# A change to a kernel

A Trainium2 kernel in raw Bass. Each change is traced through the code before it is run; then its result is given, and at the end why.

## The inputs

From the reference program:

~~~python
D_MODEL = 1024
BATCH = 1
SEQ = 512
DEPTH = 1
DEC_BATCH = 1
DEC_SEQ = 512
PAST_LEN = 128
GRID_W = 64
ROPE_THETA = 10000.0
Q_BLOCK = 128
RMS_EPS = 1e-6
GQA_HEADS = 8
GQA_KV_HEADS = 2
GQA_HEAD_DIM = 64
MLA_HEADS = 8
MLA_Q_LORA = 256
MLA_KV_LORA = 128
MLA_NOPE = 64
MLA_ROPE = 32
MLA_V = 64
D_GQA_OUT = GQA_HEADS * GQA_HEAD_DIM
D_MLA_OUT = MLA_HEADS * MLA_V
D_MIX = D_GQA_OUT + D_MLA_OUT
IN_SPLITS = (
    GQA_HEADS * GQA_HEAD_DIM,
    GQA_KV_HEADS * GQA_HEAD_DIM,
    GQA_KV_HEADS * GQA_HEAD_DIM,
    MLA_Q_LORA,
    MLA_KV_LORA,
    MLA_ROPE,
)
D_IN = sum(IN_SPLITS)
N_EXPERTS = 16
CAPACITY_FACTOR = 2
D_FF_EXPERT = 1024
kernel_name = "hybrid_gqa_mla_ec_moe_encoder"
_drawn_inputs = setup_inputs
def setup_inputs(seed: int = 0) -> dict:
    key = jax.random.key(seed)
    ks = jax.random.split(key, 24)
    f32 = jnp.float32
    def nrm(k, shape, fan_in):
        return jax.random.normal(k, shape, f32) * (fan_in ** -0.5)
    def gain(k, n):
        return 1.0 + 0.02 * jax.random.normal(k, (n,), f32)
    return {
        'x_prompt': jax.random.normal(ks[0], (BATCH, SEQ, D_MODEL), f32),
        'x_sample': jax.random.normal(ks[1], (DEC_BATCH, DEC_SEQ, D_MODEL), f32),
        'norm_attn': gain(ks[2], D_MODEL),
        'w_in': nrm(ks[3], (D_MODEL, D_IN), D_MODEL),
        'gqa_q_norm': gain(ks[4], GQA_HEAD_DIM),
        'gqa_k_norm': gain(ks[5], GQA_HEAD_DIM),
        'mla_q_a_norm': gain(ks[6], MLA_Q_LORA),
        'mla_w_uq': nrm(ks[7], (MLA_Q_LORA, MLA_HEADS * (MLA_NOPE + MLA_ROPE)), MLA_Q_LORA),
        'mla_q_nope_norm': gain(ks[8], MLA_NOPE),
        'mla_q_pe_norm': gain(ks[9], MLA_ROPE),
        'mla_kv_a_norm': gain(ks[10], MLA_KV_LORA),
        'mla_w_ukv': nrm(ks[11], (MLA_KV_LORA, MLA_HEADS * (MLA_NOPE + MLA_V)), MLA_KV_LORA),
        'mla_k_nope_norm': gain(ks[12], MLA_NOPE),
        'mla_k_pe_norm': gain(ks[13], MLA_ROPE),
        'out_norm_a': gain(ks[14], D_GQA_OUT),
        'out_norm_b': gain(ks[15], D_MLA_OUT),
        'w_o': nrm(ks[16], (D_MIX, D_MODEL), D_MIX),
        'norm_ffn': gain(ks[17], D_MODEL),
        'w_router': nrm(ks[18], (D_MODEL, N_EXPERTS), D_MODEL),
        'w_gate': nrm(ks[19], (N_EXPERTS, D_MODEL, D_FF_EXPERT), D_MODEL),
        'w_up': nrm(ks[20], (N_EXPERTS, D_MODEL, D_FF_EXPERT), D_MODEL),
        'w_down': nrm(ks[21], (N_EXPERTS, D_FF_EXPERT, D_MODEL), D_FF_EXPERT),
    }
def setup_inputs(seed=0):
    import zlib
    import numpy as np
    out = dict(_drawn_inputs(seed))
    spreads = {}
    factors = {'gqa_q_norm': 4.338,
     'gqa_k_norm': 3.893,
     'mla_q_a_norm': 3.763,
     'mla_q_nope_norm': 4.543,
     'mla_q_pe_norm': 6.606,
     'mla_k_nope_norm': 4.623,
     'mla_k_pe_norm': 7.026,
     'out_norm_a': 4.165,
     'out_norm_b': 4.308,
     'norm_ffn': 4.272}
    for name, (base, spread) in spreads.items():
        noise = np.random.default_rng([zlib.crc32(name.encode()), seed]).standard_normal(out[name].shape)
        drawn = base * np.exp(spread * noise) if base else spread * noise
        out[name] = __import__('jax').numpy.asarray(drawn.astype(out[name].dtype))
    for name, factor in factors.items():
        out[name] = (out[name] * factor).astype(out[name].dtype)
    return out
~~~

## The kernel

This version passes the check below. Parts that the changes do not touch are left out, as marked.

~~~python
from contextlib import ExitStack
import numpy as np
import concourse.bass as bass
from concourse import mybir
F32 = mybir.dt.float32
F32R = mybir.dt.float32r
U32 = mybir.dt.uint32
ALU = mybir.AluOpType
ACT = mybir.ActivationFunctionType
AX = mybir.AxisListType
P = 128
BANK = 512
EPS = 1e-6
SETS, SEQ, D = 2, 512, 1024
GRID_W, ROPE_THETA = 64, 10000.0
TS = SEQ // P
T = SETS * TS
KD = D // P
QH, KVH, HD = 8, 2, 64
MH, Q_LORA, KV_LORA, NOPE, PE_D, VD = 8, 256, 128, 64, 32, 64
QK = NOPE + PE_D
C_K = QH * HD
C_V = C_K + KVH * HD
C_CQ = C_V + KVH * HD
C_CKV = C_CQ + Q_LORA
C_KPE = C_CKV + KV_LORA
D_IN = C_KPE + PE_D
UQ = MH * QK
UKV = MH * (NOPE + VD)
KB = NOPE + PE_D + VD
HEADS = QH + MH
GROUP = QH // KVH
O_PARTS = [(0, QH), (QH, QH + MH // 2), (QH + MH // 2, HEADS)]
EXPERTS, FF = 16, 1024
# ... lines 35 to 40 left out
G_ATTN, G_QA, G_KVA, G_OUT, G_QN, G_KN, G_ROWS = 0, 8, 10, 11, 19, 20, 21
# ... lines 42 to 44 left out
def rotary_tables():
    out = []
    for rot in (HD, PE_D):
        half = rot // 2
        inv = (ROPE_THETA ** (-np.arange(0, half, 2, dtype=np.float32) / half)).astype(np.float32)
        row = np.repeat(np.arange(SEQ // GRID_W, dtype=np.float32), GRID_W)
# ... lines 51 to 71 left out
class Steps:
    def __init__(self, engine, sem):
        self.engine, self.sem, self.n = engine, sem, 0
    def did(self, instruction):
        instruction.then_inc(self.sem, 1)
        self.n += 1
    def wait(self):
        self.engine.wait_ge(self.sem, self.n)
def build(nc, a, out):
# ... lines 81 to 89 left out
    with ExitStack() as ctx:
        sb = lambda name, shape, dt=F32: ctx.enter_context(nc.sbuf_tensor(name, shape, dt))
        ps = ctx.enter_context(nc.psum_tensor("ps", [P, 8, BANK], F32))
# ... lines 93 to 97 left out
        k["gq"] = sb("gq", [P, TS, 2, HD])
        k["gk"] = sb("gk", [P, TS, 2, HD])
        k["gqp"] = sb("gqp", [P, TS, 2, PE_D])
        k["gkp"] = sb("gkp", [P, TS, 2, PE_D])
        k["gcol"] = sb("gcol", [P, G_ROWS])
# ... lines 103 to 117 left out
        rows = Map(arena)
        pj = rows("pj", [P, TS, D_IN])
        q_rows = rows("q_rows", [P, TS, MH, QK])
        kv_rows = rows("kv_rows", [P, TS, MH, KB])
# ... lines 122 to 185 left out
        wo = {}
# ... lines 187 to 229 left out
        o_stored = ctx.enter_context(nc.semaphore("o_stored"))
        wo_loaded = ctx.enter_context(nc.semaphore("wo_loaded"))
# ... lines 232 to 235 left out
def project(phase, a, x_dram, k, tp, w, att, pj, q_rows, kv_rows, w_raw, uq_raw, ukv_raw, ps, banks, pj_dram, q_dram, kv_dram):
    x, xhi, xlo, chi, clo, sq, ra, small = (tp[n] for n in ("x", "xhi", "xlo", "chi", "clo", "sq", "ra", "small"))
    sqk, sqq = tp["sqk"], tp["sqq"]
    heads = QH + KVH
    LAST = T - 1
# ... lines 241 to 243 left out
    ssk, rsk = small[:, 48:48 + MH], small[:, 56:56 + MH]
    ssb, rsb = small[:, 64:64 + 2 * MH], small[:, 80:80 + 2 * MH]
# ... lines 246 to 250 left out
    rows_ready, mla_ready = sem("rows_ready"), sem("mla_ready")
# ... lines 252 to 255 left out
    whi_done, wlo_done = sem("whi_done"), sem("wlo_done")
    ssx_done, rx_done = sem("ssx_done"), sem("rx_done")
    xt_ready, xhi_done, xlo_done = sem("xt_ready"), sem("xhi_done"), sem("xlo_done")
    lat_done, lat_squared, proj_done, row_copied, row_squared = (
        sem(n) for n in ("lat_done", "lat_squared", "proj_done", "row_copied", "row_squared"))
# ... lines 261 to 263 left out
    ukv_done, kv_done = sem("ukv_done"), sem("kv_done")
    stat_l, stat_a, stat_k, stat_b = sem("stat_l"), sem("stat_a"), sem("stat_k"), sem("stat_b")
    rl_done, ra_done, rk_done, rb_done = sem("rl_done"), sem("ra_done"), sem("rk_done"), sem("rb_done")
# ... lines 267 to 269 left out
    def sync_program(sp):
# ... lines 271 to 273 left out
        for row, name, n in ((G_ATTN, "norm_attn", D), (G_QA, "mla_q_a_norm", Q_LORA),
                             (G_KVA, "mla_kv_a_norm", KV_LORA), (G_OUT, "out_norm_a", C_K),
                             (G_OUT + C_K // P, "out_norm_b", MH * VD)):
            sp.dma_start(tp["grow"][row:row + n // P, :], a[name].rearrange("(r c) -> r c", c=P)).then_inc(gains_loaded, 16)
        for row, name in ((G_QN, "mla_q_nope_norm"), (G_KN, "mla_k_nope_norm")):
            sp.dma_start(tp["grow"][row:row + 1, 0:NOPE], a[name].rearrange("(r c) -> r c", r=1)).then_inc(gains_loaded, 16)
# ... lines 280 to 286 left out
        for t in range(2, T):
# ... lines 288 to 291 left out
            if u >= 0:
                sp.wait_ge(rows_ready, u + 1)
                sp.dma_start(pj_dram[:, u, :], pj[:, u, 0:C_CQ]).then_inc(pj_stored[u], 16)
                sp.wait_ge(mla_ready, u + 1)
                sp.dma_start(q_dram[:, u, :], q_rows[:, u].rearrange("p h c -> p (h c)")).then_inc(mla_stored[u], 16)
                sp.dma_start(kv_dram[:, u, :], kv_rows[:, u].rearrange("p h c -> p (h c)")).then_inc(mla_stored[u], 16)
# ... lines 298 to 304 left out
        sp.wait_ge(proj_done, T)
        sp.dma_start(qB[:].rearrange("p t h c -> p t (h c)"), q_dram).then_inc(mla_back, 16)
        sp.dma_start(kvB[:].rearrange("p t h c -> p t (h c)"), kv_dram).then_inc(mla_back, 16)
    def gpsimd_program(pool):
        steps = Steps(pool, psteps)
# ... lines 310 to 312 left out
        steps.wait()
# ... lines 314 to 322 left out
        def inverse_root(dst, src, scale, done):
            steps.did(pool.tensor_scalar(src, src, scale, EPS, ALU.mult, ALU.add))
            steps.wait()
            pool.tensor_tensor(dst, src, k["minus_half"][:, 0:src.shape[1]], ALU.pow).then_inc(done, 1)
        def mean(src, at):
            steps.did(pool.tensor_tensor(src, src, k["invn"][:, at:at + src.shape[1]], ALU.mult))
            steps.wait()
# ... lines 330 to 339 left out
        def query_roots(u):
            pool.wait_ge(stat_b, u + 1)
            mean(ssb, STATS)
            inverse_root(rsb, ssb, 1.0, rb_done)
        def key_roots(u):
            pool.wait_ge(stat_k, u + 1)
            inverse_root(rsk, ssk, 1.0 / NOPE, rk_done)
        x_root(0)
        x_root(1)
# ... lines 349 to 356 stand in the diff
            if t >= 1:
                key_roots(t - 1)
                if t + 1 < T:
                    x_root(t + 1)
        row_roots(LAST)
        return query_roots, key_roots
    def tensor_program(pe):
# ... lines 364 to 366 left out
        def x_transposes(t):
            pe.wait_ge(x_loaded[t % 2], 16 * (t // 2 + 1))
            if t:
                pe.wait_ge(xlo_done, 2 * t)
# ... lines 371 to 384 left out
        def queries(u):
            pe.wait_ge(clo_done, u + 1)
            if u:
                pe.wait_ge(kv_done, 3 * u)
            for n in range(2):
                dst = u_ps[:, n * BANK:n * BANK + half]
                for i in range(2):
                    for lhs, rhs in ((chi, "uqhi"), (chi, "uqlo"), (clo, "uqhi")):
                        last = pe.matmul(dst, lhs[:, i, :], w[rhs][:, i, n * half:(n + 1) * half],
                                         start=(i == 0 and rhs == "uqhi" and lhs is chi), stop=(i == 1 and lhs is clo))
            last.then_inc(uq_done, 1)
        def keys_values(u):
# ... lines 397 to 410 left out
        def project_latents(t):
            pe.wait_ge(xlo_done, 2 * t + 2)
# ... lines 413 to 418 left out
            for c in range(KD):
                chunk(t, c, groups[1])
        def project_keys_values(t):
# ... lines 422 to 427 stand in the diff
                x_transposes(1)
            if c % 4 == 0:
                pe.wait_ge(xlo_done, c // 4 + 1)
            pe.wait_ge(wlo_done, c + 1)
            latent = chunk(0, c, groups[0])
            if c == KD - 1:
                latent.then_inc(lat_done, 1)
# ... lines 435 to 446 stand in the diff
            else:
                keys_values(t - 1)
                if t + 1 < T:
# ... lines 450 to 458 stand in the diff
            for i in range(KD):
                act.wait_ge(w_loaded[i], 16)
# ... lines 461 to 466 stand in the diff
                               scale=k["gcol"][:, G_QA + i:G_QA + i + 1]).then_inc(whi_done, 1)
            act.activation(w["ukvhi"][:], ukv_raw[:], ACT.Copy, scale=k["gcol"][:, G_KVA:G_KVA + 1]).then_inc(whi_done, 1)
        def x_high(t):
            act.wait_ge(x_loaded[t % 2], 16 * (t // 2 + 1))
            for b in range(2):
                act.wait_ge(xt_ready, 2 * t + b + 1)
                if t >= 2 and b == 0:
                    act.wait_ge(proj_done, t - 1)
                act.activation(xhi[t % 2][:, 4 * b:4 * b + 4, :], xt_ps[b].rearrange("p (a c) -> p a c", a=4),
                               ACT.Copy).then_inc(xhi_done, 1)
# ... lines 477 to 482 left out
        def latent_rows(t):
            act.wait_ge(lat_done, t + 1)
            act.wait_ge(rx_done, t + 1)
# ... lines 486 to 492 stand in the diff
            act.wait_ge(lat_copied, t + 1)
            act.activation(sq[:, C_CQ:D_IN], pj[:, t % TS, C_CQ:D_IN], ACT.Square).then_inc(lat_squared, 1)
        def latents_high(u):
# ... lines 496 to 498 left out
            act.activation(chi[:], c_ps.rearrange("p (a c) -> p a c", a=3), ACT.Copy).then_inc(chi_done, 1)
        def queries(u):
            act.wait_ge(uq_done, u + 1)
            if u >= TS:
                act.wait_ge(mla_stored[u - TS], 32)
            act.activation(q_rows[:, u % TS].rearrange("p (n h) c -> p n (h c)", n=2),
                           ps[:, 6:8, 0:half], ACT.Copy).then_inc(q_copied, 1)
            if u:
                act.wait_ge(stat_b, u)
            act.activation(sqq[:].rearrange("p (n c) -> p n c", n=2), ps[:, 6:8, 0:half], ACT.Square).then_inc(q_copied, 1)
        def rows(t):
            act.wait_ge(proj_done, t + 1)
            act.wait_ge(ssx_done, min(t + 2, T))
            act.wait_ge(stat_a, t)
            act.activation(pj[:, t % TS, 0:C_CQ], row_ps, ACT.Copy, scale=rx[:, t:t + 1]).then_inc(row_copied, 1)
            act.wait_ge(row_copied, t + 1)
            act.activation(sq[:, 0:C_V], pj[:, t % TS, 0:C_V], ACT.Square).then_inc(row_squared, 1)
        def keys_values(u):
            act.wait_ge(ukv_done, u + 1)
            nope = u_ps.rearrange("p (h c) -> p h c", h=MH)[:, :, 0:NOPE]
            value = u_ps.rearrange("p (h c) -> p h c", h=MH)[:, :, NOPE:NOPE + VD]
            if u:
                act.wait_ge(stat_k, u)
            act.activation(sqk[:].rearrange("p (h c) -> p h c", h=MH), nope, ACT.Square).then_inc(kv_done, 1)
            act.activation(kv_rows[:, u % TS, :, 0:NOPE], nope, ACT.Copy).then_inc(kv_done, 1)
            act.activation(kv_rows[:, u % TS, :, QK:KB], value, ACT.Copy).then_inc(kv_done, 1)
# ... lines 525 to 530 stand in the diff
            latent_rows(t)
            if t == 1:
                latents_high(0)
                x_high(2)
                queries(0)
                keys_values(0)
            else:
                keys_values(t - 1)
# ... lines 539 to 547 stand in the diff
            return col.unsqueeze(2).to_broadcast([P, n, m])
        def rotate(rows_ap, heads, rot, tab_ap, tmp):
            v = rows_ap.rearrange("p h (a b q) -> p h a b q", a=2, b=2)
            tv = tmp.rearrange("p (h a b q) -> p h a b q", h=heads, a=2, b=2)
            sin = tab_ap[:, 1, :].rearrange("p (a b q) -> p a b q", a=2, b=2)
            for b in range(2):
                for i in range(2):
                    steps.did(dve.tensor_tensor(tv[:, :, i, b, :], v[:, :, i, 1 - b, :],
                                                sin[:, i, b, :].unsqueeze(1).to_broadcast([P, heads, rot // 4]), ALU.mult))
            steps.wait()
            steps.did(dve.tensor_tensor(rows_ap, rows_ap, tab_ap[:, 0, :].unsqueeze(1).to_broadcast([P, heads, rot]), ALU.mult))
            steps.wait()
            return dve.tensor_tensor(rows_ap, rows_ap, tmp.rearrange("p (h c) -> p h c", h=heads), ALU.add)
        def split_weights():
            for i in range(KD):
                gain = k["gcol"][:, G_ATTN + i:G_ATTN + i + 1]
                dve.wait_ge(whi_done, 2 * i + 1)
                dve.scalar_tensor_tensor(out=w["latlo"][:, i, :], in0=w_raw[:, i, C_CQ:D_IN], scalar=gain,
                                         in1=w["lathi"][:, i, :].bitcast(F32), op0=ALU.mult, op1=ALU.subtract)
# ... lines 567 to 572 stand in the diff
                                         in1=w["uqhi"][:, i, :].bitcast(F32), op0=ALU.mult, op1=ALU.subtract).then_inc(wlo_done, 1)
            dve.wait_ge(whi_done, 2 * KD + 3)
            dve.scalar_tensor_tensor(out=w["ukvlo"][:], in0=ukv_raw[:], scalar=k["gcol"][:, G_KVA:G_KVA + 1],
                                     in1=w["ukvhi"][:].bitcast(F32), op0=ALU.mult, op1=ALU.subtract).then_inc(wlo_done, 1)
        def tables():
            dve.wait_ge(tables_loaded, 5 * 16)
            at = 0
            for name, rot, c0 in (("gq", HD, 0), ("gk", HD, 0), ("gqp", PE_D, 2 * HD), ("gkp", PE_D, 2 * HD)):
# ... lines 581 to 591 left out
            steps.wait()
        dve.wait_ge(gt_ready, 1)
        dve.tensor_copy(k["gcol"][:], ps[:, 5, 0:G_ROWS]).then_inc(gcol_ready, 1)
        dve.wait_ge(gcol_ready, 1)
        dve.tensor_scalar(k["gcol"][:, G_QN:G_QN + 1], k["gcol"][:, G_QN:G_QN + 1], float(QK) ** -0.5, None,
                          ALU.mult).then_inc(gcol_ready, 1)
        def x_low(t):
            for b in range(2):
                dve.wait_ge(xhi_done, 2 * t + b + 1)
                cols = slice(4 * b, 4 * b + 4)
                dve.tensor_tensor(xlo[t % 2][:, cols, :], xt_ps[b].rearrange("p (a c) -> p a c", a=4),
                                  xhi[t % 2][:, cols, :].bitcast(F32), ALU.subtract).then_inc(xlo_done, 1)
# ... lines 604 to 607 left out
        def latent_stats(t):
            dve.wait_ge(lat_squared, t + 1)
            steps.did(dve.tensor_reduce(ssl[:, 0:1], sq[:, C_CQ:C_CKV], AX.X, ALU.add))
            steps.did(dve.tensor_reduce(ssl[:, 1:2], sq[:, C_CKV:C_KPE], AX.X, ALU.add))
            dve.tensor_reduce(ssl[:, 2:3], sq[:, C_KPE:D_IN], AX.X, ALU.add).then_inc(stat_l, 1)
        def latent_norms(t):
            row = pj[:, t % TS, :]
            dve.wait_ge(rl_done, t + 1)
            steps.did(dve.tensor_scalar(row[:, C_CKV:C_KPE], row[:, C_CKV:C_KPE], rsl[:, 1:2], None, ALU.mult))
            dve.tensor_scalar(row[:, C_CQ:C_CKV], row[:, C_CQ:C_CKV], rsl[:, 0:1], None, ALU.mult).then_inc(c_normed, 1)
            steps.did(dve.tensor_scalar(row[:, C_KPE:D_IN], row[:, C_KPE:D_IN], rsl[:, 2:3], None, ALU.mult))
        def row_stats(t):
            dve.wait_ge(row_squared, t + 1)
            dve.tensor_reduce(ssa, sq[:, 0:C_V].rearrange("p (h c) -> p h c", h=heads), AX.X, ALU.add).then_inc(stat_a, 1)
        def row_norms(t):
            qk = pj[:, t % TS, 0:C_V].rearrange("p (h c) -> p h c", h=heads)
# ... lines 624 to 640 stand in the diff
            steps.did(dve.tensor_reduce(ssb[:, 0:MH], squares[:, :, 0:NOPE], AX.X, ALU.add))
            dve.tensor_reduce(ssb[:, MH:2 * MH], squares[:, :, NOPE:QK], AX.X, ALU.add).then_inc(stat_b, 1)
# ... lines 643 to 665 stand in the diff
        tables()
# ... lines 667 to 680 stand in the diff
                latent_norms(t)
# ... lines 682 to 690 stand in the diff
def attend(phase, project_signals, a, k, att, wo, ps, banks, o_rows, o_stored, wo_loaded):
    rows_ready, mla_ready, kv_done, proj_done, row_copied, pj_back, mla_back, xlo_done, clo_done = (
        project_signals[n] for n in ("rows_ready", "mla_ready", "kv_done", "proj_done", "row_copied", "pj_back", "mla_back",
                                     "xlo_done", "clo_done"))
    STEPS = 8
# ... lines 696 to 702 stand in the diff
    for g in range(ALL):
        h = g % HEADS
        if h >= QH or h % GROUP == 0:
            preps.append(("k", g))
        key_of[g] = sum(1 for kind, _ in preps if kind == "k") - 1
        preps.append(("q", g))
    prep_index = {p: n for n, p in enumerate(preps)}
    due = {}
    for kind, g in preps:
# ... lines 712 to 721 left out
    wo_hi, wo_scaled, wo_lo = sem("wo_hi"), sem("wo_scaled"), sem("wo_lo")
    def rows_of(g):
        return att["rows"][g // HEADS]
    def value_of(g):
        pj, _, kv_rows = rows_of(g)
# ... lines 727 to 731 left out
    def wait_for_rows(engine, g):
# ... lines 733 to 736 left out
        elif g == HEADS:
            engine.wait_ge(rows_ready, T)
        elif g == HEADS + QH:
            engine.wait_ge(mla_ready, T)
    def pair_cols(u):
        return slice(u % 2 * P, (u % 2 + 1) * P)
    def sync_program(sp):
        for s in range(SETS):
            for h0, h1 in O_PARTS:
                cols = slice(h0 * VD, h1 * VD)
                sp.wait_ge(o_done, HEADS * s + h1)
                sp.dma_start(o_rows[TS * s:TS * (s + 1), :, cols].rearrange("t p d -> p t d"),
                             att["rows"][s][0][:, :, cols]).then_inc(o_stored, 16)
            if s == 0:
                sp.wait_ge(o_stored, 16 * len(O_PARTS))
                for i in range(KD // 2):
                    if i >= 2:
                        sp.wait_ge(wo_lo, 2 * (i - 1))
                    sp.dma_start(wo["raw"][:, 2 * (i % 2):2 * (i % 2) + 2, :],
                                 a["w_o"].rearrange("(k p) n -> p k n", p=P)[:, 2 * i:2 * i + 2, :]).then_inc(wo_loaded, 16)
# ... lines 757 to 765 stand in the diff
        keys = [g for kind, g in preps if kind == "k"]
        pool.wait_ge(proj_done, T)
        for n, g in enumerate(keys):
            wait_for_rows(pool, g)
            if n >= 2:
                pool.wait_ge(pv_done, TS // 2 * keys[n - 1])
            v = att["v"][n % 2]
# ... lines 773 to 784 stand in the diff
            h = g % HEADS
            if kind == "k":
                wait_for_rows(pe, g)
            if n:
                pe.wait_ge(prep_lo, n)
            for i in range(TS):
                if h < QH:
                    c = h * HD if kind == "q" else C_K + h // GROUP * HD
                    src, dst = pj[:, i, c:c + HD], ps[0:HD, PREP, i * P:(i + 1) * P]
                else:
                    src = q_rows[:, i, h - QH, :] if kind == "q" else kv_rows[:, i, h - QH, 0:QK]
                    dst = ps[0:QK, PREP, i * P:(i + 1) * P]
                last = pe.transpose(dst, src, k["ident"][:])
            last.then_inc(prep_ready, 1)
# ... lines 799 to 823 left out
        def values(m):
            g, qi = units[2 * m]
            pe.wait_ge(ptlo_done, 2 * m + 2)
            if qi == 0:
                pe.wait_ge(vlo_done, key_of[g] + 1)
                if g == 0:
                    pe.wait_ge(kv_done, 3 * T)
# ... lines 831 to 841 left out
        def transpose_output(g):
            pe.wait_ge(ot_added, g + 1)
            if g:
                pe.wait_ge(o_done, g)
# ... lines 846 to 853 stand in the diff
            for kind, g in due.get(u, []):
                prepare(kind, g)
            if u < NU:
                scores(u)
            if 0 <= u - 3 < NU:
                transpose_probs(u - 3)
            if u >= 10 and (u - 10) % TS == 0:
# ... lines 861 to 867 stand in the diff
            act.wait_ge(prep_ready, n + 1)
            if kind == "q":
                dst = qhi[g % 2]
                if g >= 2:
                    act.wait_ge(score_ready, TS * (g - 1))
            else:
                dst = khi[key_of[g] % 2]
                if key_of[g] >= 2:
                    act.wait_ge(score_ready, TS * (g - 1))
            src = ps[:, PREP, :]
            if h < QH and kind == "q":
                act.activation(dst[0:HD, :], src[0:HD, :], ACT.Copy, scale=float(HD) ** -0.5).then_inc(prep_hi, 1)
            elif h < QH:
                act.activation(dst[0:HD, :], src[0:HD, :], ACT.Copy)
                act.activation(dst[HD:P, :], src[0:HD, :], ACT.Copy).then_inc(prep_hi, 1)
# ... lines 883 to 890 stand in the diff
                act.wait_ge(pv_done, TS // 2 * (g + 1))
                if g:
                    act.wait_ge(ot_added, g)
                act.activation(otv[:], ps[VD:P, OT_BANK, :], ACT.Copy).then_inc(ot_copied, 1)
            for kind, g in due.get(u, []):
                prepare(kind, g)
# ... lines 897 to 903 left out
            if u == 2:
                keys_values(T - 1)
            if 0 <= u - 3 < NU:
                v = u - 3
                act.wait_ge(pt_ready, v + 1)
                if v >= 4:
# ... lines 910 to 921 stand in the diff
            dve.wait_ge(prep_hi, n + 1)
            src = ps[:, PREP, :]
            if h < QH and kind == "q":
                dst = qhi[g % 2]
                dve.scalar_tensor_tensor(out=dst[HD:P, :], in0=src[0:HD, :], scalar=float(HD) ** -0.5,
                                         in1=dst[0:HD, :].bitcast(F32), op0=ALU.mult, op1=ALU.subtract).then_inc(prep_lo, 1)
            elif h < QH:
                kk = key_of[g] % 2
                for part in (slice(0, HD), slice(HD, P)):
                    last = dve.tensor_tensor(klo[kk][part, :], src[0:HD, :], khi[kk][part, :].bitcast(F32), ALU.subtract)
                last.then_inc(prep_lo, 1)
            else:
                hi, lo = (qhi[g % 2], qlo[g % 2]) if kind == "q" else (khi[key_of[g] % 2], klo[key_of[g] % 2])
# ... lines 935 to 942 stand in the diff
                dve.wait_ge(ot_copied, g + 1)
                if g:
                    dve.wait_ge(o_ready, g)
                dve.tensor_tensor(ot[:], ps[0:VD, OT_BANK, :], otv[:], ALU.add).then_inc(ot_added, 1)
# ... lines 947 to 958 left out
            if u >= 10 and (u - 10) % TS == 0:
                g = (u - 10) // TS
                h = g % HEADS
                pj, rsum = rows_of(g)[0], att["rsum"][:, g % 2, :]
                dve.wait_ge(exp_done, TS * (g + 1))
                dve.reciprocal(rsum, att["sum"][:, TS * g:TS * (g + 1)]).then_inc(rsum_done, 1)
                dve.wait_ge(o_ready, g + 1)
                dve.wait_ge(rsum_done, g + 1)
# ... lines 967 to 982 stand in the diff
    with Phase(nc, "p") as phase:
        project_programs, signals = project(phase, a, x_dram, k, temps, w, att, pj, q_rows, kv_rows, w_raw, uq_raw, ukv_raw,
                                            ps, banks, pj_dram, q_dram, kv_dram)
        attend_programs = attend(phase, signals, a, k, att, wo, ps, banks, o_rows, o_stored, wo_loaded)
        with nc.Block() as block:
            @block.sync
            def _(sp):
                project_programs[0](sp)
                attend_programs[0](sp)
            @block.gpsimd
            def _(pool):
# ... lines 994 to 1003 stand in the diff
def load_chunk(sp, a, moe, raw_loaded, slot, name, e, i):
    src = a[name][bass.ds(e, 1), 2 * i * P:2 * (i + 1) * P, :].rearrange("e (k p) n -> p (e k) n", p=P)
    dst = moe["raw"][slot][:].rearrange("p (k n) -> p k n", k=2)
    sp.dma_start(dst, src).then_inc(raw_loaded[slot], 16)
def route(nc, a, x_dram, k, wo, moe, ps, banks, o_rows, out_rows, h2_rows, raw_loaded, o_stored):
    o, xr, h2, gffn, sq, wr, small = (wo[n] for n in ("o", "x", "h2", "gffn", "sq", "wr", "small"))
    othi, otlo, x1, h2T = (wo[n] for n in ("othi", "otlo", "x1", "h2T"))
# ... lines 1011 to 1016 left out
    with Phase(nc, "m") as phase:
# ... lines 1018 to 1026 left out
        with nc.Block() as block:
# ... lines 1028 to 1044 left out
            def _(pool):
                steps = Steps(pool, psteps)
                def inverse_root(dst, src, n, done):
                    steps.did(pool.tensor_scalar(src, src, 1.0 / n, EPS, ALU.mult, ALU.add))
                    steps.wait()
# ... lines 1050 to 1122 left out
            def _(act):
# ... lines 1124 to 1133 left out
                for t in range(T + 2):
                    if t + 1 < T:
                        squares(t + 1)
                    if t >= 2:
                        u = t - 2
                        for b in range(2):
# ... lines 1140 to 1142 left out
                            act.activation(h2T[:, 4 * b:4 * b + 4, :], ps[:, HT[b], :].rearrange("p (a c) -> p a c", a=4),
                                           ACT.Copy).then_inc(ht_copied, 1)
                    if t < T:
                        for b in range(2):
# ... lines 1147 to 1149 left out
                            act.activation(othi[t % 2][:, 4 * b:4 * b + 4, :], ps[:, OT[b], :].rearrange("p (a c) -> p a c", a=4),
                                           ACT.Copy).then_inc(othi_done, 1)
# ... lines 1152 to 1163 left out
            def _(dve):
                steps = Steps(dve, vsteps)
                def group_rows(t):
                    dve.wait_ge(ro_done, t + 1)
                    for n in range(2):
                        cols = slice(n * C_K, (n + 1) * C_K)
                        dve.tensor_scalar(o[t % 3][:, cols], o[t % 3][:, cols], ro(t)[:, n:n + 1], None, ALU.mult).then_inc(on_done, 1)
                group_rows(0)
                for t in range(T + 3):
# ... lines 1173 to 1189 left out
                    if 1 <= t <= T:
# ... lines 1191 to 1196 left out
                        dve.scalar_tensor_tensor(out=h2[u % 2][:], in0=x1[u % 2][:], scalar=r2(u), in1=gffn[:],
                                                 op0=ALU.mult, op1=ALU.mult).then_inc(h2_done, 1)
                    if 2 <= t <= T + 1:
# ... lines 1200 to 1205 left out
                        dve.tensor_scalar(aff, aff, lrec(u), None, ALU.mult).then_inc(aff_done, 1)
# ... lines 1207 to 1214 left out
def top_eight(dve, k, s, r, steps):
# ... lines 1216 to 1218 left out
    steps.wait()
    steps.did(dve.max_index(k["idx8"][:, cols], k["gates"][:, cols], aff))
    steps.wait()
    steps.did(dve.match_replace(aff, k["gates"][:, cols], aff, -1.0))
    steps.wait()
def experts(nc, a, k, moe, ps, banks, out, h2_dram, raw_loaded):
    raw, hi, lo = moe["raw"], moe["hi"], moe["lo"]
    xe, xehi, xelo, silu, h, hthi, htlo, y = (moe[n] for n in ("xe", "xehi", "xelo", "silu", "h", "hthi", "htlo", "y"))
    X, G, U, Y = (0, 1), (2, 3), (4, 5), (6, 7)
    LAST = EXPERTS - 1
# ... lines 1229 to 1241 left out
    with Phase(nc, "m") as phase:
# ... lines 1243 to 1251 left out
        with nc.Block() as block:
# ... lines 1253 to 1270 left out
            def _(pool):
# ... lines 1272 to 1288 left out
                for j in range(POOL_LO):
                    pool.wait_ge(hi_done, j + 1)
                    pool.tensor_tensor(lo[j][:], raw[j][:], hi[j][:].bitcast(F32), ALU.subtract).then_inc(lo_done, 1)
# ... lines 1292 to 1305 left out
                for n in range(2):
                    pool.wait_ge(y_done, 2 * LAST + n + 1)
# ... lines 1308 to 1311 left out
            def _(pe):
# ... lines 1313 to 1343 left out
                def last_down():
                    for n in range(2):
                        for d in range(DOWN_CHUNKS):
                            w = slot_of(EXPERTS, d)
                            if n == 0:
                                pe.wait_ge(lo_done, TAIL + d + 1)
                                if d % 2 == 0:
                                    pe.wait_ge(htlo_done, 2 * LAST + d // 2 + 1)
# ... lines 1352 to 1358 left out
                def turn(e, more):
# ... lines 1360 to 1373 left out
                    else:
                        pe.wait_ge(h_done, 2 * LAST + 1)
# ... lines 1376 to 1378 left out
                    if not more:
                        pe.wait_ge(h_done, 2 * LAST + 2)
# ... lines 1381 to 1398 left out
            def _(act):
                def split(e, j):
# ... lines 1401 to 1404 left out
                    act.activation(hi[s][:], raw[s][:], ACT.Copy).then_inc(hi_done, 1)
                def high(dst, b, ready, n, done):
                    act.wait_ge(ready, n)
                    act.activation(dst[:, 4 * b:4 * b + 4, :], ps[:, X[b], :].rearrange("p (a c) -> p a c", a=4), ACT.Copy).then_inc(done, 1)
# ... lines 1409 to 1412 left out
                def turn(e, more):
# ... lines 1414 to 1431 left out
                    for n in range(2):
                        act.activation(y[:, n * BANK:(n + 1) * BANK], ps[:, Y[n], :], ACT.Copy,
                                       scale=moe["gT"][:, bass.ds(e - 1, 1)]).then_inc(y_done, 1)
# ... lines 1435 to 1452 left out
                act.wait_ge(added, 16 * LAST)
                for n in range(2):
                    act.wait_ge(y_half, n + 1)
                    act.activation(y[:, n * BANK:(n + 1) * BANK], ps[:, G[n], :], ACT.Copy,
                                   scale=moe["gT"][:, LAST:LAST + 1]).then_inc(y_done, 1)
            @block.vector
            def _(dve):
                steps = Steps(dve, vsteps)
                def split(e, j):
                    s = slot_of(e, j)
                    dve.wait_ge(hi_done, at(e, j) + 1)
                    dve.tensor_tensor(lo[s][:], raw[s][:], hi[s][:].bitcast(F32), ALU.subtract).then_inc(lo_done, 1)
                def low(dst, part, b, ready, n, done):
                    dve.wait_ge(ready, n)
                    cols = slice(4 * b, 4 * b + 4)
                    dve.tensor_tensor(dst[:, cols, :], ps[:, X[b], :].rearrange("p (a c) -> p a c", a=4),
                                      part[:, cols, :].bitcast(F32), ALU.subtract).then_inc(done, 1)
                def product(e):
                    for n in range(2):
                        cols = slice(n * BANK, (n + 1) * BANK)
                        dve.wait_ge(silu_done, 2 * e + n + 1)
                        dve.tensor_tensor(h[:, cols], ps[:, U[n], :], silu[:, cols], ALU.mult).then_inc(h_done, 1)
# ... lines 1475 to 1540 left out
~~~

## The check

Each version is built for the chip and then run in the instruction-level simulator with its race detector on. The run must end, and the outputs must be finite and agree with the reference within bounds. A version can fail by a data race, a semaphore race, a deadlock, NaN or inf, wrong values, a read of memory that it has not written, or a refusal by the build. The simulator fills memory that was never written with NaN and refuses most reads of bytes that still belong to an earlier tile.

## Change 1, to the kernel above

~~~diff
--- before.py
+++ after.py
@@ -349,8 +349,8 @@
         for t in range(T):
             if t >= 1:
                 row_roots(t - 1)
-                if t >= 2:
-                    query_roots(t - 1)
+            if t >= 2:
+                query_roots(t - 1)
             latent_roots(t)
             if t == 1:
                 query_roots(0)
@@ -422,6 +422,13 @@
             for c in range(KD):
                 last = chunk(t, c, groups[2])
             last.then_inc(proj_done, 1)
+        def first_key():
+            pe.wait_ge(xlo_done, 2 * T)
+        def finish_tile(between):
+            project_keys_values(LAST)
+            between()
+            queries(LAST)
+            return keys_values
         x_transposes(0)
         for c in range(KD):
             if c == 2:
@@ -435,12 +442,12 @@
             chunk(0, c, groups[1])
             last = chunk(0, c, groups[2])
         last.then_inc(proj_done, 1)
-        pe.wait_ge(wlo_done, KD + 3)
         for t in range(1, T):
             project_latents(t)
             if t == 1:
                 latent_transposes(0)
                 x_transposes(2)
+                pe.wait_ge(wlo_done, KD + 3)
                 queries(0)
                 project_queries(1)
                 keys_values(0)
@@ -450,9 +457,10 @@
                     x_transposes(t + 1)
                 project_queries(t)
             latent_transposes(t)
+            if t == LAST:
+                return first_key, finish_tile
             project_keys_values(t)
             queries(t)
-        return keys_values
     def scalar_program(act):
         def split_weights():
             act.wait_ge(gcol_ready, 2)
@@ -461,6 +469,7 @@
                 gain = k["gcol"][:, G_ATTN + i:G_ATTN + i + 1]
                 act.activation(w["lathi"][:, i, :], w_raw[:, i, C_CQ:D_IN], ACT.Copy, scale=gain).then_inc(whi_done, 1)
                 act.activation(w["rowhi"][:, i, :], w_raw[:, i, 0:C_CQ], ACT.Copy, scale=gain).then_inc(whi_done, 1)
+        def split_up_weights():
             act.wait_ge(u_loaded, 32)
             for i in range(2):
                 act.activation(w["uqhi"][:, i, :], uq_raw[:, i, :], ACT.Copy,
@@ -486,7 +495,7 @@
             act.wait_ge(ssx_done, max(2, t + 1))
             act.wait_ge(stat_l, t)
             if t == 0:
-                act.wait_ge(wlo_done, KD + 3)
+                act.wait_ge(wlo_done, KD)
             if t >= TS:
                 act.wait_ge(pj_stored[t - TS], 16)
             act.activation(pj[:, t % TS, C_CQ:D_IN], lat_ps, ACT.Copy, scale=rx[:, t:t + 1]).then_inc(lat_copied, 1)
@@ -525,6 +534,7 @@
         x_high(0)
         split_weights()
         x_high(1)
+        split_up_weights()
         latent_rows(0)
         rows(0)
         for t in range(1, T):
@@ -539,9 +549,10 @@
                 if t + 1 < T:
                     x_high(t + 1)
             latents_high(t)
+            if t == LAST:
+                return rows, queries, keys_values
             rows(t)
             queries(t)
-        return keys_values
     def vector_program(dve):
         steps = Steps(dve, vsteps)
         def broadcast(col, n, m):
@@ -567,6 +578,7 @@
                 dve.wait_ge(whi_done, 2 * i + 2)
                 dve.scalar_tensor_tensor(out=w["rowlo"][:, i, :], in0=w_raw[:, i, 0:C_CQ], scalar=gain,
                                          in1=w["rowhi"][:, i, :].bitcast(F32), op0=ALU.mult, op1=ALU.subtract).then_inc(wlo_done, 1)
+        def split_up_weights():
             for i in range(2):
                 dve.wait_ge(whi_done, 2 * KD + 1 + i)
                 dve.scalar_tensor_tensor(out=w["uqlo"][:, i, :], in0=uq_raw[:, i, :], scalar=k["gcol"][:, G_QA + i:G_QA + i + 1],
@@ -624,17 +636,22 @@
             dve.wait_ge(ra_done, t + 1)
             steps.did(dve.tensor_tensor(qk, qk, broadcast(rsa, heads, HD), ALU.mult))
             steps.wait()
-        def rotations(t):
-            i = t % TS
-            row = pj[:, i, :]
-            qk = row[:, 0:C_V].rearrange("p (h c) -> p h c", h=heads)
-            kpe = row[:, C_KPE:D_IN].rearrange("p (h c) -> p h c", h=1)
-            steps.did(rotate(kpe, 1, PE_D, k["gkp"][:, i], ra[:, 0:PE_D]))
+        def rotate_keys_pe(t):
+            kpe = pj[:, t % TS, C_KPE:D_IN].rearrange("p (h c) -> p h c", h=1)
+            steps.did(rotate(kpe, 1, PE_D, k["gkp"][:, t % TS], ra[:, 0:PE_D]))
             steps.wait()
-            steps.did(rotate(qk[:, 0:QH], QH, HD, k["gq"][:, i], ra[:, 0:C_K]))
-            rotate(qk[:, QH:], KVH, HD, k["gk"][:, i], ra[:, C_K:C_V]).then_inc(rows_ready, 1)
+        def rotate_queries(t):
+            q = pj[:, t % TS, 0:C_K].rearrange("p (h c) -> p h c", h=QH)
+            steps.did(rotate(q, QH, HD, k["gq"][:, t % TS], ra[:, 0:C_K]))
+        def rotate_keys(t):
+            keys = pj[:, t % TS, C_K:C_V].rearrange("p (h c) -> p h c", h=KVH)
+            rotate(keys, KVH, HD, k["gk"][:, t % TS], ra[:, C_K:C_V]).then_inc(rows_ready, 1)
             steps.wait()
             dve.wait_ge(rows_ready, t + 1)
+        def rotations(t):
+            rotate_keys_pe(t)
+            rotate_queries(t)
+            rotate_keys(t)
         def query_stats(u):
             dve.wait_ge(q_copied, 2 * (u + 1))
             squares = sqq[:].rearrange("p (h c) -> p h c", h=MH)
@@ -643,23 +660,32 @@
         def key_stats(u):
             dve.wait_ge(kv_done, 3 * u + 1)
             dve.tensor_reduce(ssk, sqk[:].rearrange("p (h c) -> p h c", h=MH), AX.X, ALU.add).then_inc(stat_k, 1)
-        def mla_norms(u):
+        def mla_parts(u):
             i = u % TS
             kn, q = kv_rows[:, i, :, 0:NOPE], q_rows[:, i]
-            dve.wait_ge(kv_done, 3 * u + 3)
-            steps.did(dve.tensor_copy(kv_rows[:, i, :, NOPE:QK],
-                                      pj[:, i, C_KPE:D_IN].unsqueeze(1).to_broadcast([P, MH, PE_D])))
-            dve.wait_ge(rk_done, u + 1)
-            steps.did(dve.tensor_tensor(kn, kn, broadcast(rsk, MH, NOPE), ALU.mult))
-            dve.wait_ge(rb_done, u + 1)
-            steps.did(dve.tensor_tensor(q[:, :, 0:NOPE], q[:, :, 0:NOPE], broadcast(rsb[:, 0:MH], MH, NOPE), ALU.mult))
-            steps.did(dve.tensor_tensor(q[:, :, NOPE:QK], q[:, :, NOPE:QK], broadcast(rsb[:, MH:2 * MH], MH, PE_D), ALU.mult))
-            steps.wait()
-            rotate(q[:, :, NOPE:QK], MH, PE_D, k["gqp"][:, i], ra[:, 0:MH * PE_D]).then_inc(mla_ready, 1)
-            dve.wait_ge(mla_ready, u + 1)
+            def shared_keys():
+                dve.wait_ge(kv_done, 3 * u + 3)
+                steps.did(dve.tensor_copy(kv_rows[:, i, :, NOPE:QK],
+                                          pj[:, i, C_KPE:D_IN].unsqueeze(1).to_broadcast([P, MH, PE_D])))
+            def keys():
+                dve.wait_ge(rk_done, u + 1)
+                steps.did(dve.tensor_tensor(kn, kn, broadcast(rsk, MH, NOPE), ALU.mult))
+            def queries():
+                dve.wait_ge(rb_done, u + 1)
+                steps.did(dve.tensor_tensor(q[:, :, 0:NOPE], q[:, :, 0:NOPE], broadcast(rsb[:, 0:MH], MH, NOPE), ALU.mult))
+            def queries_pe():
+                steps.did(dve.tensor_tensor(q[:, :, NOPE:QK], q[:, :, NOPE:QK], broadcast(rsb[:, MH:2 * MH], MH, PE_D), ALU.mult))
+                steps.wait()
+                rotate(q[:, :, NOPE:QK], MH, PE_D, k["gqp"][:, i], ra[:, 0:MH * PE_D]).then_inc(mla_ready, 1)
+                dve.wait_ge(mla_ready, u + 1)
+            return shared_keys, keys, queries, queries_pe
+        def mla_norms(u):
+            for part in mla_parts(u):
+                part()
         x_low(0)
         split_weights()
         x_low(1)
+        split_up_weights()
         latent_stats(0)
         row_stats(0)
         latent_norms(0)
@@ -667,14 +693,17 @@
         for t in range(1, T):
             if t >= 2:
                 query_stats(t - 1)
-            row_norms(t - 1)
-            rotations(t - 1)
-            latent_stats(t)
+                row_norms(t - 1)
+                rotations(t - 1)
             if t == 1:
                 latents_low(0)
                 x_low(2)
+            latent_stats(t)
+            if t == 1:
+                latent_norms(1)
+                row_norms(0)
+                rotations(0)
                 query_stats(0)
-                latent_norms(1)
                 key_stats(0)
             else:
                 key_stats(t - 1)
@@ -682,9 +711,10 @@
                 if t + 1 < T:
                     x_low(t + 1)
             latents_low(t)
+            if t == LAST:
+                return row_stats, query_stats, key_stats, row_norms, rotate_keys_pe, rotate_queries, rotate_keys, mla_parts
             mla_norms(t - 1)
             row_stats(t)
-        return query_stats, key_stats, row_norms, rotations, mla_norms
     signals = {"rows_ready": rows_ready, "mla_ready": mla_ready, "kv_done": kv_done, "proj_done": proj_done,
                "row_copied": row_copied, "pj_back": pj_back, "mla_back": mla_back, "xlo_done": xlo_done, "clo_done": clo_done}
     return (sync_program, gpsimd_program, tensor_program, scalar_program, vector_program), signals
@@ -696,7 +726,6 @@
     ALL = SETS * HEADS
     units = [(g, i) for g in range(ALL) for i in range(TS)]
     NU = len(units)
-    SECOND = HEADS * TS
     qhi, khi = att["hi"]
     qlo, klo = att["lo"]
     preps, key_of = [], {}
@@ -757,9 +786,11 @@
     def gpsimd_program(pool, query_roots, key_roots):
         def split_output_weights(pool, i):
             gain, raw = k["gcol"][:, G_OUT + i:G_OUT + i + 1], wo["raw"][:, i % 4, :]
-            pool.wait_ge(wo_hi, i + 1)
+            pool.wait_ge(wo_loaded, 16 * (KD // 2) if i >= KD - 4 else 16 * 2)
             pool.tensor_scalar(raw, raw, gain, None, ALU.mult).then_inc(wo_scaled, 1)
             pool.wait_ge(wo_scaled, i + 1)
+            pool.tensor_copy(wo["hi"][:, i, :], raw).then_inc(wo_hi, 1)
+            pool.wait_ge(wo_hi, i + 1)
             pool.tensor_tensor(wo["lo"][:, i, :], raw, wo["hi"][:, i, :].bitcast(F32), ALU.subtract).then_inc(wo_lo, 1)
         split_after = {HEADS + GROUP: (0, 1), HEADS + QH: (2, 3), HEADS + QH + 1: (4,), HEADS + QH + 2: (5,),
                        HEADS + QH + 3: (6,), HEADS + QH + 4: (7,)}
@@ -773,12 +804,12 @@
             pool.tensor_copy(v[:, :, 0, :], value_of(g)).then_inc(vhi_done, 1)
             pool.wait_ge(vhi_done, n + 1)
             pool.tensor_tensor(v[:, :, 1, :], value_of(g), v[:, :, 0, :].bitcast(F32), ALU.subtract).then_inc(vlo_done, 1)
-            if n == 0:
+            if n == 1:
                 query_roots(T - 1)
                 key_roots(T - 1)
             for i in split_after.get(g, ()):
                 split_output_weights(pool, i)
-    def tensor_program(pe, keys_values):
+    def tensor_program(pe, first_key, finish_tile):
         def prepare(kind, g):
             n = prep_index[kind, g]
             pj, q_rows, kv_rows = rows_of(g)
@@ -846,8 +877,9 @@
             for i in range(TS):
                 last = pe.transpose(ps[:, O_BANK, i * VD:(i + 1) * VD], ot[:, i * P:(i + 1) * P], k["ident"][0:VD, 0:VD])
             last.then_inc(o_ready, 1)
-        for kind, g in due.get(-1, []):
-            prepare(kind, g)
+        first_key()
+        prepare("k", 0)
+        keys_values = finish_tile(lambda: prepare("q", 0))
         for u in range(NU + STEPS):
             if u == 2:
                 keys_values(T - 1)
@@ -861,7 +893,7 @@
                 transpose_output((u - 10) // TS)
             if u >= 6 and u % 2 == 0 and (u - 6) // 2 < PAIRS:
                 values((u - 6) // 2)
-    def scalar_program(act, keys_values):
+    def scalar_program(act, rows, queries, keys_values):
         def prepare(kind, g):
             n = prep_index[kind, g]
             h = g % HEADS
@@ -883,8 +915,11 @@
             else:
                 gain = G_QN if kind == "q" else G_KN
                 act.activation(dst[0:QK, :], src[0:QK, :], ACT.Copy, scale=k["gcol"][0:QK, gain:gain + 1]).then_inc(prep_hi, 1)
-        for kind, g in due.get(-1, []):
-            prepare(kind, g)
+        act.wait_ge(proj_done, T - 1)
+        prepare("k", 0)
+        rows(T - 1)
+        prepare("q", 0)
+        queries(T - 1)
         for u in range(NU + STEPS):
             if u >= 9 and (u - 9) % TS == 0:
                 g = (u - 9) // TS
@@ -910,12 +945,7 @@
                     act.wait_ge(pv_done, v // 2 - 1)
                 act.activation(pthi[v // 2 % 2][:, :, pair_cols(v)],
                                ps[:, T_BANKS[v % 2], :].rearrange("p (a c) -> p a c", a=TS), ACT.Copy).then_inc(pthi_done, 1)
-            if u >= SECOND and u % 4 == 2 and 4 <= (u - SECOND) // 4 < KD + 4:
-                i = (u - SECOND) // 4 - 4
-                act.wait_ge(wo_loaded, 16 * (KD // 2) if i >= KD - 4 else 16 * 2)
-                act.activation(wo["hi"][:, i, :], wo["raw"][:, i % 4, :], ACT.Copy,
-                               scale=k["gcol"][:, G_OUT + i:G_OUT + i + 1]).then_inc(wo_hi, 1)
-    def vector_program(dve, query_stats, key_stats, row_norms, rotations, mla_norms):
+    def vector_program(dve, row_stats, query_stats, key_stats, row_norms, rotate_keys_pe, rotate_queries, rotate_keys, mla_parts):
         def prepare(kind, g):
             n = prep_index[kind, g]
             h = g % HEADS
@@ -935,8 +965,14 @@
                 gain = G_QN if kind == "q" else G_KN
                 dve.scalar_tensor_tensor(out=lo[0:QK, :], in0=src[0:QK, :], scalar=k["gcol"][0:QK, gain:gain + 1],
                                          in1=hi[0:QK, :].bitcast(F32), op0=ALU.mult, op1=ALU.subtract).then_inc(prep_lo, 1)
-        for kind, g in due.get(-1, []):
-            prepare(kind, g)
+        LAST = T - 1
+        before, last = mla_parts(LAST - 1), mla_parts(LAST)
+        slots = {2: before[0], 3: before[1], 5: before[2], 7: before[3], 11: lambda: query_stats(LAST),
+                 12: lambda: key_stats(LAST), 15: lambda: row_norms(LAST), 19: lambda: rotate_keys_pe(LAST),
+                 23: lambda: rotate_queries(LAST), 27: lambda: rotate_keys(LAST), 31: last[0], 33: last[1], 37: last[2], 41: last[3]}
+        prepare("k", 0)
+        row_stats(LAST)
+        prepare("q", 0)
         for u in range(NU + STEPS):
             if u >= 9 and (u - 9) % TS == 0:
                 g = (u - 9) // TS
@@ -967,16 +1003,8 @@
                 dve.tensor_tensor(pj[:, :, h * VD:(h + 1) * VD],
                                   ps[:, O_BANK, 0:TS * VD].rearrange("p (i c) -> p i c", i=TS),
                                   rsum.unsqueeze(2).to_broadcast([P, TS, VD]), ALU.mult).then_inc(o_done, 1)
-            if u == 2:
-                query_stats(T - 1)
-            elif u == 5:
-                key_stats(T - 1)
-            elif u == 12:
-                row_norms(T - 1)
-            elif u == 15:
-                rotations(T - 1)
-            elif u == 20:
-                mla_norms(T - 1)
+            if u in slots:
+                slots[u]()
     return sync_program, gpsimd_program, tensor_program, scalar_program, vector_program
 def project_and_attend(nc, a, x_dram, k, temps, w, att, wo, pj, q_rows, kv_rows, w_raw, uq_raw, ukv_raw,
                        ps, banks, o_rows, o_stored, wo_loaded, pj_dram, q_dram, kv_dram):
@@ -994,10 +1022,10 @@
                 attend_programs[1](pool, *project_programs[1](pool))
             @block.tensor
             def _(pe):
-                attend_programs[2](pe, project_programs[2](pe))
+                attend_programs[2](pe, *project_programs[2](pe))
             @block.scalar
             def _(act):
-                attend_programs[3](act, project_programs[3](act))
+                attend_programs[3](act, *project_programs[3](act))
             @block.vector
             def _(dve):
                 attend_programs[4](dve, *project_programs[4](dve))
~~~

### Trace

1. Hunks, in order.
 - Pool loop: `query_roots(t - 1)` is dedented.
 - PE: `first_key` and `finish_tile`; the `wlo_done` wait for KD+3 moves; an early return at t == LAST.
 - Scalar: `split_up_weights` after `x_high(1)`; the wait in `latent_rows(0)` falls from KD+3 to KD; an early return.
 - Vector: a matching `split_up_weights`; rotations and `mla_norms` cut into parts; t = 1 reordered; early return with eight closures.
 - Pool attend: `wo["hi"]` is now made there (`wo_loaded`, `wo_scaled`, `wo_hi`, `wo_lo`); last roots at n == 1.
 - Attend PE, scalar, vector: k0 and q0 interleaved with the last tile (PREP, `prep_*`, row and u banks); vector `slots` 2 to 41.
 - Block: unpacked returns.

2. Pool loop. t >= 2 implies t >= 1, so the call order is unchanged at t = 0, 1, 2 and 7. Nothing follows from it.

3. Weight split. Scalar does `split_weights` (whi_done 16), `x_high(1)`, then three up weights (19). Vector does `split_weights` (wlo_done 8), `x_low(1)`, then waits 17, 18, 19 and reaches wlo_done 11. Is there a cycle? `x_high(1)` needs the transposes of tile 1, which PE issues at c == 2 after at most two chunks, needing wlo_done 2. Vector reaches that count from scalar's `split_weights` alone. `x_low(1)` needs only `x_high(1)`. No cycle. The first PE reader of uq weights is `queries(0)`, directly behind `pe.wait_ge(wlo_done, KD + 3)`; the latents of tile 1 use lat weights, covered by wlo_done 8.

4. `latent_rows(0)` now writes pj after wlo_done 8. Question: does pj share bytes with `uq_raw` or `ukv_raw`, still read by vector until 11? `rows = Map(arena)` places pj first, but the raw map's lines are left out. For q_rows and kv_rows the order stays firm: scalar `queries(0)` and `keys_values(0)` wait on PE results that come behind KD+3. For pj the w_raw reads are finished at 8. A small open risk remains on the unseen placement.

5. Vector at t = 1: `latents_low(0)`, `x_low(2)`, `latent_stats(1)`, `latent_norms(1)`, `row_norms(0)`, `rotations(0)`, `query_stats(0)`, `key_stats(0)`. Scalar does `latent_rows(1)`, `latents_high(0)`, `x_high(2)`, `queries(0)`, `keys_values(0)`. `x_high(2)` waits proj_done 1, issued before the loop. `latent_stats(1)` waits lat_squared 2, posted before `latents_high(0)`. Pool does `row_roots(0)` (stat_a 1 is already posted), `latent_roots(1)`, `query_roots(0)`, `key_roots(0)`: the order in which vector posts. `rsa` is rewritten only after `row_stats(1)`, behind `row_norms(0)`, which ends with `steps.wait()`. Closed.

6. End of projection, T = 8, LAST = 7. PE: transposes of latents 7, `first_key` (xlo_done 16, already required by `project_latents(7)`), k0, `project_keys_values(7)`, q0, `queries(7)`. Scalar: proj_done 7, k0, `rows(7)`, q0, `queries(7)`. Vector: k0, `row_stats(7)`, q0.
 - k0 has n = 0: PE posts prep_ready 1, scalar prep_hi 1, vector prep_lo 1.
 - PE then posts proj_done 8; `rows(7)` waits proj_done 8 and stat_a 7. The latter is from `row_stats(6)`, at the end of t = 6, before the early return.
 - q0 waits prep_lo 1 on PE, then prep_ready 2 on scalar. Vector's `row_stats(7)` waits row_squared 8 from `rows(7)`, before scalar's q0.
 - `queries(7)`: PE waits clo_done 8 and kv_done 21; both come from loop t = 7. Scalar waits stat_b 7, from `query_stats(6)`.
 No cycle on the printed lines. `wait_for_rows` at g = 0 and the `pj_back` load are partly left out; the printed `sp.wait_ge(proj_done, T)` stands after those lines, ahead of the q and kv loads only.

7. Memory of k0. khi[0] and klo[0] are now written before the last projection matmuls. `act.wait_ge(proj_done, T - 1)` orders scalar behind tile 6's matmuls, and klo follows through prep_hi. That is sufficient for a home in tile 6's parity of xhi/xlo and insufficient for tile 7's; the home is not printed. q0 follows `rows(7)`, hence proj_done 8. PREP's previous use, if an xt bank, ended at xlo_done 16.

8. u banks: scalar reads banks 6 and 7 in `queries(7)` after q0, so scores(0) can now overlap that read. Do scores use those banks? PE's `keys_values(7)` at u == 2 writes u_ps between scores, with no score wait printed, which suggests other banks; the bank numbers are left out. `values` at g = 0 waits kv_done 24.

9. Slots. u = 2, 3, 5, 7 run the parts for tile 6: kv_done 21, rk_done 7, rb_done 7 all come from the loops. `rsk` and `rsb` are overwritten by pool only after stat_b 8 (slot 11) and stat_k 8 (slot 12); slot 7 holds a `steps.wait()` and a wait on mla_ready 7, so the old reads are complete. Slot 15 needs ra_done 8 from `row_roots(LAST)`. Slot 19 writes tmp `ra` and waits; slot 23 uses columns 0 to 511 and slot 27 columns 512 to 639, disjoint. Slot 27 ends with `steps.wait()` and rows_ready 8. Slot 31 reads the rotated kpe after that. Slots 33 and 37 want rk_done 8 and rb_done 8; slot 41 posts mla_ready 8. Consumers are at g = 16 and g = 24, whose units start at 64 and 96, so vector reaches its slots first.

10. Pool roots at n == 1. v[0] and v[1] (g = 0, 4) need no pv wait. The roots then need slots 11 and 12, which do not depend on g = 8's value. n = 2 waits pv_done 8, the values of g = 0 to 3. No cycle. v[1] is now written without waiting for stat_b 8; v[0] was already written without that wait. The address of v is left out.

11. Longer lives: sqq is read at 11 rather than 2, sqk at 12 rather than 5. Overlay with attention buffers is not printed. `ra` lived to slot 20 before, so it was already disjoint from those written by then.

12. `wo`. i = 0 to 3 wait 32, both first loads complete; pair 2 waits wo_lo 2 and pair 3 waits wo_lo 4; i = 4 to 7 wait 64. Pool scales raw, waits wo_scaled i+1, copies to hi, waits wo_hi i+1, subtracts, posts wo_lo. The Trainium skill's GPSIMD page says consecutive Pool instructions are no barrier between cores; each dependent pair here has its wait. All operands are SBUF, so pool can access them, and a rounding copy into a tile read back by `.bitcast(F32)` is the form used for v. The raw load follows o_stored 48, so set 0's data is finished. The removed scalar block's wait on `wo_loaded` moved with it.

13. Names: vector returns eight closures and eight parameters take them; `keys_values` is bound from `finish_tile` before u == 2. `due.get(-1)` is replaced by exactly k0 and q0. Were q1 due at -1, it would be lost; the due lines are left out, and q1 is first needed at unit 4.

14. Weighing. Every printed count closes, including the end-of-projection handshake. The remaining risk is overlay: pj against uq_raw, khi[0] against xhi[1], v[1], sqq. The riskiest new access is khi[0] before the last projection matmuls, closed as far as printed by `act.wait_ge(proj_done, T - 1)`. A pass is the forecast; a data race would be the first failure.

Verdict before the run: it passes the check (chance of passing: 70 in 100).

### Result

The version passed the check. It also gave the right result on a Trainium2 chip.

## Why change 1 passed

A near version failed with a data race:

~~~text
RaceCondition: Single-core race (core 0)
READ(small_61) without proper synchronization with prior op WRITE(small_61) which is Pool instruction #111, but this READ is only synchronized with Pool instructions through #108.
Prior Instruction I-459 :  PL TensorTensor wait:S[pool_steps_p]>=57 out=[dt.float32@small_61_set+80:[[128, 128], [1, 16]]] in=[dt.float32@small_61_set+64:[[128, 128], [1, 16]], dt.float32@minus_half_set:[[16, 128], [1, 16]]] op=AluOpType.pow  update:S[rb_done_p]++1
[cut]
~~~

From that version to this one:

~~~diff
--- before.py
+++ after.py
@@ -805,5 +805,5 @@
             pool.wait_ge(vhi_done, n + 1)
             pool.tensor_tensor(v[:, :, 1, :], value_of(g), v[:, :, 0, :].bitcast(F32), ALU.subtract).then_inc(vlo_done, 1)
-            if n == 0:
+            if n == 1:
                 query_roots(T - 1)
                 key_roots(T - 1)
@@ -968,5 +968,5 @@
         LAST = T - 1
         before, last = mla_parts(LAST - 1), mla_parts(LAST)
-        slots = {2: lambda: query_stats(LAST), 4: before[0], 5: before[1], 7: before[2], 9: before[3],
+        slots = {2: before[0], 3: before[1], 5: before[2], 7: before[3], 11: lambda: query_stats(LAST),
                  12: lambda: key_stats(LAST), 15: lambda: row_norms(LAST), 19: lambda: rotate_keys_pe(LAST),
                  23: lambda: rotate_queries(LAST), 27: lambda: rotate_keys(LAST), 31: last[0], 33: last[1], 37: last[2], 41: last[3]}
~~~

The place most easily broken is `rsb`, columns 80 to 95 of `small`, which holds one tile's query roots at a time. Tile 6's roots are read in `before[2]` and `before[3]`, guarded by `dve.wait_ge(rb_done, u + 1)`, that is 7. This wait proves that tile 6's roots were written; it cannot hold back tile 7's overwrite. Pool starts that overwrite after `pool.wait_ge(stat_b, u + 1)`, that is 8, which `query_stats(LAST)` posts.

Here `query_stats(LAST)` stands at slot 11. `before[2]` and `before[3]` run at slots 5 and 7, and the latter passes `steps.wait()` and `dve.wait_ge(mla_ready, u + 1)`. Vector therefore posts stat_b 8 only after the old reads are complete.

The near version put `query_stats(LAST)` at slot 2 and those readers at 7 and 9. Its message names Pool #111, a pow into `small_61` offset 80, 16 wide, updating `rb_done_p`: `query_roots(LAST)` writing `rsb`. The reader is not named; `before[2]` is likely. The rule, that a read needs an order against every write to its bytes, is the message's.

Moving the roots from n == 0 to n == 1 orders nothing on Vector; the slot order is what protects. That move alone was not run.

The trace in hindsight. Step 9 decided it: "`rsk` and `rsb` are overwritten by pool only after stat_b 8 (slot 11) and stat_k 8 (slot 12)", against slots 3, 5 and 7. The near version broke the `rsb` half of that order, with stat_b 8 at slot 2 before the reads at 7 and 9; it kept the `rsk` half, read at slot 5 and requested at slot 12. Step 14 put the greatest risk at khi[0] instead, which no run shows failing.



Steps 4, 7, 8, 10, 11 and 13 left doubts on unprinted placements, bank numbers or due entries; step 6 left part of the `pj_back` load. The pass shows that none of these fails in the simulator, and the separate chip run gave the right result.

To carry over. When deferred work on two successive tiles shares one statistics buffer, check that the later tile's request is posted after the earlier tile's last read; a wait for the earlier count does not stop the next overwrite.
